# A change to a kernel

A Trainium2 kernel in Tile for eight cores. Each change is traced through the code before it is run; then its result is given, and at the end why.

## The inputs

From the reference program:

~~~python
D_MODEL = 1024
BATCH = 1
SEQ = 2048
DEPTH = 2
CHUNK = 64
HEAD_DIM = 64
ROPE_THETA = 10000.0
EPS = 1e-6
NEG_INF = -1e30
A_Q_HEADS = 8
A_KV_HEADS = 2
A_WINDOW = 128
A_WIN_CHUNKS = A_WINDOW // CHUNK
B_HEADS = 8
B_PREV_CHUNKS = 8
B_MAX_REL = 128
C_HEADS = 8
C_V_DIM = 2 * HEAD_DIM
Q_BLOCK = 128
A_Q = A_Q_HEADS * HEAD_DIM
A_KV = A_KV_HEADS * HEAD_DIM
A_W = A_Q
B_W = B_HEADS * HEAD_DIM
EVEN_IN = A_Q + 2 * A_KV + A_W + 4 * B_W
EVEN_MIX = A_W + B_W
C_QK = C_HEADS * 2 * HEAD_DIM
C_W = C_HEADS * C_V_DIM
ODD_IN = 2 * C_QK + 2 * C_W
N_EVEN = (DEPTH + 1) // 2
N_ODD = DEPTH // 2
EVEN_SIZES = (A_Q, A_KV, A_KV, A_W, B_W, B_W, B_W, B_W)
kernel_name = "chunk_causal_hybrid_swa_relbias_diffattn"
_drawn_inputs = setup_float32
def setup_float32(seed: int = 0) -> dict:
    key = jax.random.key(0)
    ks = jax.random.split(key, 24)
    f32 = jnp.float32
    def gain(k, shape):
        return jnp.ones(shape, f32) + 0.02 * jax.random.normal(k, shape, f32)
    return {
        "x": jax.random.normal(ks[0], (BATCH, SEQ, D_MODEL), f32),
        "ev_norm": gain(ks[1], (N_EVEN, D_MODEL)),
        "ev_w_in": jax.random.normal(ks[2], (N_EVEN, D_MODEL, EVEN_IN), f32) * D_MODEL ** -0.5,
        "ev_w_out": jax.random.normal(ks[3], (N_EVEN, EVEN_MIX, D_MODEL), f32) * EVEN_MIX ** -0.5,
        "ev_a_q_norm": gain(ks[4], (N_EVEN, HEAD_DIM)),
        "ev_a_k_norm": gain(ks[5], (N_EVEN, HEAD_DIM)),
        "ev_a_sinks": jax.random.normal(ks[6], (N_EVEN, A_Q_HEADS), f32),
        "ev_b_q_norm": gain(ks[7], (N_EVEN, HEAD_DIM)),
        "ev_b_k_norm": gain(ks[8], (N_EVEN, HEAD_DIM)),
        "ev_b_rel_bias": 0.5 * jax.random.normal(ks[9], (N_EVEN, B_HEADS, 2 * B_MAX_REL + 1), f32),
        "od_norm": gain(ks[10], (N_ODD, D_MODEL)),
        "od_w_in": jax.random.normal(ks[11], (N_ODD, D_MODEL, ODD_IN), f32) * D_MODEL ** -0.5,
        "od_w_out": jax.random.normal(ks[12], (N_ODD, C_W, D_MODEL), f32) * C_W ** -0.5,
        "od_q_norm": gain(ks[13], (N_ODD, HEAD_DIM)),
        "od_k_norm": gain(ks[14], (N_ODD, HEAD_DIM)),
        "od_lambda_q1": 0.1 * jax.random.normal(ks[15], (N_ODD, HEAD_DIM), f32),
        "od_lambda_k1": 0.1 * jax.random.normal(ks[16], (N_ODD, HEAD_DIM), f32),
        "od_lambda_q2": 0.1 * jax.random.normal(ks[17], (N_ODD, HEAD_DIM), f32),
        "od_lambda_k2": 0.1 * jax.random.normal(ks[18], (N_ODD, HEAD_DIM), f32),
        "od_subln": gain(ks[19], (N_ODD, C_V_DIM)),
    }
def setup_float32(seed=0):
    import zlib
    import numpy as np
    out = dict(_drawn_inputs(seed))
    spreads = {}
    factors = {'ev_norm': 8.0,
     'ev_a_q_norm': 8.0,
     'ev_a_k_norm': 8.0,
     'ev_a_sinks': 8.0,
     'ev_b_q_norm': 8.0,
     'ev_b_k_norm': 8.0,
     'ev_b_rel_bias': 2.875,
     'od_norm': 3.695,
     'od_q_norm': 7.012,
     'od_k_norm': 7.223,
     'od_lambda_q1': 2.692,
     'od_lambda_k1': 3.707,
     'od_lambda_q2': 2.876,
     'od_lambda_k2': 5.849,
     'od_subln': 8.0}
    for name, (base, spread) in spreads.items():
        noise = np.random.default_rng([zlib.crc32(name.encode()), seed]).standard_normal(out[name].shape)
        drawn = base * np.exp(spread * noise) if base else spread * noise
        out[name] = __import__('jax').numpy.asarray(drawn.astype(out[name].dtype))
    for name, factor in factors.items():
        out[name] = (out[name] * factor).astype(out[name].dtype)
    return out
def setup_inputs():
    return {k: jnp.asarray(v).astype(jnp.bfloat16) for k, v in setup_float32(0).items()}
~~~

## The kernel

This version passes the check below.

~~~python
import math
import numpy as np
import concourse.bass as bass
import concourse.tile as tile
from concourse import mybir
from concourse.masks import make_identity
F32 = mybir.dt.float32
F16 = mybir.dt.float16
BF16 = mybir.dt.bfloat16
ACT = mybir.ActivationFunctionType
ALU = mybir.AluOpType
AX = mybir.AxisListType
S, D, P, NT = 2048, 1024, 128, 16
EPS = 1e-6
BIG = 60000.0
GROUPS = [list(range(8))]
EVEN_OFF = dict(aq=0, ak=512, av=640, ag=768, bq=1280, bk=1792, bv=2304, bg=2816)
def input_shard_spec():
    eight = ("core_a", "core_b", "hbm")
    return {
        "ev_a_sinks": (None, eight),
        "ev_b_rel_bias": (None, eight, None),
    }
def _tables():
    inv = 1.0 / (10000.0 ** (np.arange(0, 64, 2, dtype=np.float32) / np.float32(64)))
    ang = np.arange(S, dtype=np.float32)[:, None] * inv[None, :].astype(np.float32)
    cos, sin = np.cos(ang).astype(np.float32), np.sin(ang).astype(np.float32)
    tok = lambda a: np.ascontiguousarray(a.reshape(NT, P, 32).transpose(1, 0, 2))
    ch = np.arange(S) // 64
    oh16 = (ch[None, :] % 16 == np.arange(16)[:, None]).astype(np.float32)
    oh32 = (ch[None, :] == np.arange(32)[:, None]).astype(np.float32)
    qa = np.zeros((16, S), np.float32)
    qb = np.zeros((32, S), np.float32)
    for t in range(NT):
        for cq in (2 * t, 2 * t + 1):
            cols = slice(cq * 64, cq * 64 + 64)
            okA = {(cq - j) % 16 for j in range(3)}
            okB = {(cq - j) % 16 for j in range(9)}
            for j in range(16):
                qa[j, cols] = 0.0 if j in okA else -BIG
                qb[j, cols] = 0.0 if j in okB else -BIG
            for c in range(2 * t - 8, 2 * t - 2):
                qb[16 + c % 16, cols] = 1.0
    qc = np.where(np.arange(32)[:, None] <= ch[None, :], 0.0, -BIG).astype(np.float32)
    auxA = np.stack([qa, oh16 * BIG], 1)
    auxB = np.stack([qb, np.concatenate([oh16 * BIG, oh16], 0)], 1)
    auxC = np.zeros((64, 2, S), np.float32)
    auxC[0, 1] = 1.0
    auxC[1:33] = np.stack([qc, oh32 * BIG], 1)
    return tok(cos), tok(sin), auxA.astype(np.float16), auxB.astype(np.float16), auxC.astype(np.float16)
def kernel(tc, ins, outs):
    nc = tc.nc
    out = outs[0]
    cos_np, sin_np, auxA_np, auxB_np, auxC_np = _tables()
    cos_d = nc.inline_tensor(cos_np, name="cos_tab")
    sin_d = nc.inline_tensor(sin_np, name="sin_tab")
    auxA_d = nc.inline_tensor(auxA_np, name="aux_a")
    auxB_d = nc.inline_tensor(auxB_np, name="aux_b")
    auxC_d = nc.inline_tensor(auxC_np, name="aux_c")
    lam_init = 0.8 - 0.6 * math.exp(-0.3)
    V, A, G, PE = nc.vector, nc.scalar, nc.gpsimd, nc.tensor
    pid = nc.partition_id()
    from contextlib import ExitStack
    with ExitStack() as es:
        es.enter_context(nc.allow_non_contiguous_dma(reason="small gathers"))
        es.enter_context(nc.allow_low_precision(reason="fp16 operands"))
        cst = es.enter_context(tc.tile_pool(name="cst", bufs=1))
        wk = es.enter_context(tc.tile_pool(name="wk", bufs=3))
        sm = es.enter_context(tc.tile_pool(name="sm", bufs=6))
        l1s = ExitStack()
        l1p = l1s.enter_context(tc.tile_pool(name="l1p", bufs=1))
        xo = cst.tile([P, 2, D], BF16, name="xo")
        mhalf = cst.tile([P, 4], F32, name="mhalf")
        V.memset(mhalf[:], -0.5)
        warm = cst.tile([P, 1], F32, name="warm")
        A.activation(warm[:], mhalf[:, 0:1], ACT.Exp)
        g1 = cst.tile([P, D], BF16, name="g1", tag="gd")
        nc.sync.dma_start(out=xo[:, 0, :], in_=ins["x"][0, bass.ds(pid * 128, 128), :])
        A.dma_start(out=g1[:], in_=ins["ev_norm"][0].partition_broadcast(P))
        nc.sync.dma_start(out=xo[:, 1, :], in_=ins["x"][0, bass.ds(pid * 128 + 1024, 128), :])
        def bload(ap1d, n, name, q=G):
            t = cst.tile([P, n], BF16, name=name)
            q.dma_start(out=t[:], in_=ap1d.partition_broadcast(P))
            return t
        gaq = bload(ins["ev_a_q_norm"][0], 64, "gaq")
        gak = bload(ins["ev_a_k_norm"][0], 64, "gak")
        gbq = bload(ins["ev_b_q_norm"][0], 64, "gbq")
        gbk = bload(ins["ev_b_k_norm"][0], 64, "gbk")
        gq2 = bload(ins["od_q_norm"][0], 64, "gq2")
        gk2 = bload(ins["od_k_norm"][0], 64, "gk2")
        cosT = cst.tile([P, NT, 32], F32, name="cosT", tag="yr0")
        sinT = cst.tile([P, NT, 32], F32, name="sinT", tag="yr1")
        nc.sync.dma_start(out=cosT[:], in_=cos_d[:])
        nc.sync.dma_start(out=sinT[:], in_=sin_d[:])
        w1 = cst.tile([P, 8, 512], BF16, name="w1")
        w1v = ins["ev_w_in"][0].rearrange("(k p) n -> p k n", p=P)
        kvh = (pid // 4) * 64
        hq = pid * 64
        secs = [("aq", hq), ("bq", hq), ("ak", kvh), ("bk", hq), ("av", kvh), ("bv", hq), ("ag", hq), ("bg", hq)]
        for j, (nm, off) in enumerate(secs):
            nc.sync.dma_start(out=w1[:, :, j * 64:(j + 1) * 64], in_=w1v[:, :, bass.ds(off + EVEN_OFF[nm], 64)])
        idb = cst.tile([P, P], BF16, name="idb")
        make_identity(nc, idb[:])
        idh = cst.tile([P, P], F16, name="idh")
        V.tensor_copy(idh[:], idb[:])
        QK2 = cst.tile([P, 2, 2, S], F16, name="QK2")
        hT = [cst.tile([P, 1024], F16, name=f"hT{h}") for h in range(2)]
        yT = [cst.tile([P, 8, 128], F16, name=f"yT{h}") for h in range(2)]
        x2 = cst.tile([P, 2, D], F32, name="x2")
        def rms_scale(dst, ssq, inv_n, eps, n):
            t = sm.tile([P, n], F32, name="rms_t", tag=f"rms{n}")
            V.tensor_scalar(t[:], ssq, inv_n, eps, ALU.mult, ALU.add)
            G.tensor_tensor(dst, t[:], mhalf[:, 0:n], ALU.pow)
        def a2a(src, dst):
            with tc.collective(replica_groups=GROUPS, shared_outs=[dst[:]], sems=1) as cc:
                (recv,) = cc.sems
                inc = cc.remote_dma_broadcast_einops(dst[:], src[:], remote_sem=recv, rearrange="R p S c -> S p R c")
                cc.wait_inc(recv, inc, acquire=[dst[:]])
        def gather(src, dst):
            with tc.collective(replica_groups=GROUPS, shared_outs=[dst[:]], sems=1) as cc:
                (recv,) = cc.sems
                inc = cc.remote_dma_broadcast_einops(dst[:], src[:], remote_sem=recv, repeat="R p f -> S p R f")
                cc.wait_inc(recv, inc, acquire=[dst[:]])
        ps_ = es.enter_context(tc.tile_pool(name="ps1", bufs=1, space=bass.MemoryType.PSUM))
        class PS:
            def tile(self, shape, dt, name=None, tag=None):
                tag = tag or name
                return ps_.tile(shape, dt, name=name, tag=tag, bufs={"pj": 2, "S": 2}.get(tag, 1))
        ps = PS()
        hn = {}
        def norm(src, gain, h):
            h16 = wk.tile([P, D], F16, name="h16", bufs=1)
            ss = sm.tile([P, 1], F32, name="ss2")
            A.activation(h16[:], src, ACT.Square, accum_out=ss[:])
            rs = sm.tile([P, 1], F32, name="rs2")
            rms_scale(rs[:], ss[:], 1.0 / D, EPS, 1)
            V.scalar_tensor_tensor(h16[:], src, rs[:], gain[:], ALU.mult, ALU.mult)
            hn[h] = h16
        nsq = {}
        def power(h, n):
            if n == 0:
                nsq[h] = (wk.tile([P, D], F16, name="h16", bufs=1), sm.tile([P, 2], F32, name="ss4"))
            h16, ss = nsq[h]
            c = slice(n * 512, (n + 1) * 512)
            A.activation(h16[:, c], x2[:, h, c], ACT.Square, accum_out=ss[:, n:n + 1])
        def norm_a(h):
            h16, ss = nsq[h]
            st_ = sm.tile([P, 1], F32, name="ss2")
            V.tensor_tensor(st_[:], ss[:, 0:1], ss[:, 1:2], ALU.add)
            rs = sm.tile([P, 1], F32, name="rs2")
            rms_scale(rs[:], st_[:], 1.0 / D, EPS, 1)
            hn[h] = (h16, rs)
        def norm_b(src, gain, h):
            h16, rs = hn[h]
            V.scalar_tensor_tensor(h16[:], src, rs[:], gain[:], ALU.mult, ALU.mult)
            hn[h] = h16
        def spread(h, dst, tag="pt"):
            h16 = hn[h]
            th = ps.tile([P, 8, P], F16, name="thp", tag=tag)
            for k in range(8):
                PE.transpose(th[:, k, :], h16[:, k * P:(k + 1) * P], idh[:])
            A.copy(hT[h][:], th[:].rearrange("p k c -> p (k c)"))
            gather(hT[h], dst)
        hA1 = [cst.tile([P, 8, 1024], F16, name=f"hB{h}", tag=f"xh{h}") for h in range(2)]
        for h in range(2):
            norm(xo[:, h, :], g1, h)
            spread(h, hA1[h])
        QKa = l1p.tile([P, 2, S], F16, name="QKa")
        QKb = l1p.tile([P, 2, S], F16, name="QKb")
        V.memset(QKa[64:128], 0.0)
        V.memset(QKb[0:64], 0.0)
        nc.sync.dma_start(out=QKa[64:80], in_=auxA_d[:])
        nc.sync.dma_start(out=QKb[0:32], in_=auxB_d[:])
        rel = ins["ev_b_rel_bias"]
        T = nc.dram_tensor("rel_ext", [1, 384], BF16)
        r1 = rel[0, 0:1, :]
        nc.sync.dma_start(out=T[0:1, 0:256], in_=r1[:, 1:257])
        nc.sync.dma_start(out=T[0, 256:383].unsqueeze(1), in_=r1[0, 256:257].partition_broadcast(127))
        biasn = l1p.tile([P, 256], BF16, name="biasn")
        hk = wk.tile([P, 256], BF16, name="hk", tag="th", bufs=2)
        nc.sync.dma_start(out=hk[:], in_=bass.AP(T[:].tensor, 0, [[1, P], [1, 256]]))
        V.tensor_copy(biasn[:], hk[:, ::-1])
        cfb = cst.tile([P, 1], BF16, name="cfb")
        V.memset(cfb[:], 1.0)
        nc.sync.dma_start(out=cfb[16:32], in_=r1[0, 256:257].partition_broadcast(16))
        V.tensor_scalar(QKb[0:32, 0, :], QKb[0:32, 0, :], cfb[0:32], None, ALU.mult)
        sinkb = cst.tile([P, 1], BF16, name="sinkb")
        nc.sync.dma_start(out=sinkb[:], in_=ins["ev_a_sinks"][0].partition_broadcast(P))
        sink = cst.tile([P, 1], F32, name="sink")
        V.tensor_copy(sink[:], sinkb[:])
        nsk = cst.tile([P, 2], F32, name="nsk")
        V.memset(nsk[:], 3.0e38)
        V.tensor_scalar(nsk[:, 0:1], sinkb[:], -1.0, None, ALU.mult)
        def rope_tables(gq, gk, nm, pool):
            g = cst.tile([P, 2, 64], F32, name="gt" + nm)
            gn = cst.tile([P, 2, 64], F32, name="gn" + nm)
            V.tensor_scalar(g[:, 0, :], gq[:], 0.125, None, ALU.mult)
            V.tensor_copy(g[:, 1, :], gk[:])
            V.tensor_scalar(gn[:, :, 0:32], g[:, :, 32:64], -1.0, None, ALU.mult)
            V.tensor_copy(gn[:, :, 32:64], g[:, :, 0:32])
            c = pool.tile([P, NT, 2, 64], F32, name="C" + nm)
            s = pool.tile([P, NT, 2, 64], F32, name="Sn" + nm)
            for j in range(2):
                for tab, gg, dst in ((cosT, g, c), (sinT, gn, s)):
                    V.tensor_tensor(
                        dst[:, :, j, :].rearrange("p t (h d) -> p t h d", h=2),
                        tab[:].unsqueeze(2).to_broadcast([P, NT, 2, 32]),
                        gg[:, j, :].rearrange("p (h d) -> p h d", h=2).unsqueeze(1).to_broadcast([P, NT, 2, 32]),
                        ALU.mult)
            return c, s
        C1, S1 = rope_tables(gaq, gak, "1", l1p)
        gb = cst.tile([P, 2, 64], F32, name="gb")
        V.tensor_scalar(gb[:, 0, :], gbq[:], 0.125, None, ALU.mult)
        V.tensor_copy(gb[:, 1, :], gbk[:])
        w2 = cst.tile([P, 8, 512], BF16, name="w2")
        w2v = ins["od_w_in"][0].rearrange("(k p) n -> p k n", p=P)
        for j in range(4):
            nc.sync.dma_start(out=w2[:, :, j * 128:(j + 1) * 128], in_=w2v[:, :, bass.ds(pid * 128 + j * 1024, 128)])
        wo1 = cst.tile([P, 8, D], BF16, name="wo1", tag="wo")
        nc.sync.dma_start(out=wo1[0:64], in_=ins["ev_w_out"][0, 0:512, :].rearrange("(r p) n -> p r n", p=64))
        nc.sync.dma_start(out=wo1[64:128], in_=ins["ev_w_out"][0, 512:1024, :].rearrange("(r p) n -> p r n", p=64))
        g2 = cst.tile([P, D], BF16, name="g2", tag="gd")
        nc.sync.dma_start(out=g2[:], in_=ins["od_norm"][0].partition_broadcast(P))
        sub = bload(ins["od_subln"][0], 128, "sub", nc.sync)
        for m in range(2):
            nc.sync.dma_start(out=QK2[0:64, m], in_=auxC_d[:])
        subs = cst.tile([P, 128], F32, name="subs")
        V.tensor_scalar(subs[:], sub[:], 0.5 * (1.0 - lam_init), None, ALU.mult)
        lqs = [bload(ins["od_lambda_" + n][0], 64, "l" + n, nc.sync) for n in ("q1", "k1", "q2", "k2")]
        lsum = cst.tile([P, 2], F32, name="lsum")
        ltmp = cst.tile([P, 64], F32, name="ltmp")
        for j in range(2):
            V.tensor_tensor(ltmp[:], lqs[2 * j][:], lqs[2 * j + 1][:], ALU.mult)
            V.tensor_reduce(lsum[:, j:j + 1], ltmp[:], AX.X, ALU.add)
        lexp = cst.tile([P, 2], F32, name="lexp")
        A.activation(lexp[:], lsum[:], ACT.Exp)
        nlam = cst.tile([P, 1], F32, name="nlam")
        V.tensor_tensor(nlam[:], lexp[:, 1:2], lexp[:, 0:1], ALU.subtract)
        V.tensor_scalar(nlam[:], nlam[:], -lam_init, None, ALU.add)
        yr = [cst.tile([P, 8, 128], F16, name=f"yr{h}", tag=f"yr{h}") for h in range(2)]
        V1 = l1p.tile([P, NT, 128], F16, name="V1")
        V2 = cst.tile([P, NT, 130], F16, name="V2")
        V.memset(V2[:, :, 128:130], 1.0)
        SG = cst.tile([P, NT, 128], F16, name="SG")
        hA = [cst.tile([P, 8, 1024], F16, name=f"hA{h}", tag=f"xh{h}") for h in range(2)]
        def qk_norm(pj, eps):
            sq = wk.tile([P, 256], F32, name="sq", bufs=2)
            A.activation(sq[:], pj[:, 0:256], ACT.Square)
            ss = sm.tile([P, 4], F32, name="ss")
            V.tensor_reduce(ss[:], sq[:].rearrange("p (g d) -> p g d", g=4), AX.X, ALU.add)
            rs = sm.tile([P, 4], F32, name="rs")
            rms_scale(rs[:], ss[:], 1.0 / 64, eps, 4)
            qn = wk.tile([P, 4, 64], F32, name="qn", bufs=2)
            V.tensor_tensor(qn[:], pj[:, 0:256].rearrange("p (g d) -> p g d", g=4),
                            rs[:].unsqueeze(2).to_broadcast([P, 4, 64]), ALU.mult)
            return qn
        def put_qk(ps, qk16, dlo, dhi, t):
            tq = ps.tile([P, 2, P], F16, name="tq", tag="x")
            for j in range(2):
                PE.transpose(tq[:, j, :], qk16[:, j * 128:(j + 1) * 128], idh[:])
            c = slice(t * P, (t + 1) * P)
            V.tensor_copy(dlo[0:64, :, c], tq[0:64])
            A.copy(dhi[64:128, :, c], tq[64:128])
        st = {}
        rt2 = []
        dr = {}
        def live(t):
            return 0 <= t < NT
        def project1(t, ks):
            if not live(t):
                return
            if ks[0] == 0:
                st[t] = dict(pj=ps.tile([P, 512], F32, name="pj"))
            pj = st[t]["pj"]
            for k in ks:
                PE.matmul(pj[:], hA1[t // 8][:, t % 8, k * P:(k + 1) * P], w1[:, k, :], start=(k == 0), stop=(k == 7))
        def squares1(t):
            if not live(t):
                return
            d = st[t]
            d["sq"] = wk.tile([P, 256], F32, name="sq", bufs=2)
            A.activation(d["sq"][:], d["pj"][:, 0:256], ACT.Square)
        def gates1(t):
            if not live(t):
                return
            d = st[t]
            A.activation(V1[:, t, :], d["pj"][:, 256:384], ACT.Copy, scale=0.5)
            d["th"] = wk.tile([P, 128], F32, name="th", bufs=2)
            A.activation(d["th"][:], d["pj"][:, 384:512], ACT.Tanh, scale=0.5)
            ss = sm.tile([P, 4], F32, name="ss")
            V.tensor_reduce(ss[:], d["sq"][:].rearrange("p (g d) -> p g d", g=4), AX.X, ALU.add)
            d["rs"] = sm.tile([P, 4], F32, name="rs")
            rms_scale(d["rs"][:], ss[:], 1.0 / 64, EPS, 4)
        def swish1(t):
            if not live(t):
                return
            d = st[t]
            d["sg"] = wk.tile([P, 128], F32, name="sg", bufs=6)
            V.scalar_tensor_tensor(d["sg"][:], d["th"][:], 1.0, d["pj"][:, 384:512], ALU.add, ALU.mult)
        def rotate1(t):
            if not live(t):
                return
            d = st[t]
            qn = wk.tile([P, 4, 64], F32, name="qn", bufs=2)
            V.tensor_tensor(qn[:], d["pj"][:, 0:256].rearrange("p (g d) -> p g d", g=4),
                            d["rs"][:].unsqueeze(2).to_broadcast([P, 4, 64]), ALU.mult)
            qk16 = wk.tile([P, 2, 2, 64], F16, name="qk16")
            q4 = qn[:].rearrange("p (a b) d -> p a b d", a=2)
            G.tensor_tensor(qk16[:, :, 1, :], q4[:, :, 1, :], gb[:], ALU.mult)
            t1 = wk.tile([P, 2, 64], F32, name="t1", bufs=2)
            t2 = wk.tile([P, 2, 64], F32, name="t2", bufs=2)
            G.tensor_tensor(t1[:], q4[:, :, 0, :], C1[:, t], ALU.mult)
            for h in range(2):
                G.tensor_tensor(t2[:, :, h * 32:h * 32 + 32], q4[:, :, 0, 32 - h * 32:64 - h * 32],
                                S1[:, t, :, h * 32:h * 32 + 32], ALU.mult)
            G.tensor_tensor(qk16[:, :, 0, :], t1[:], t2[:], ALU.add)
            d["qk"] = qk16
        def turn1(t):
            if live(t):
                put_qk(ps, st[t]["qk"][:].rearrange("p a b d -> p (a b d)"), QKa, QKb, t)
        def geom1(t):
            n0 = max(0, t - 1)
            nn = (t + 1 - n0) * P
            f0 = max(0, t - 4)
            nf = max(0, (t - 1 - f0)) * P
            return n0, nn, f0, nf, 256 - nn, 512 - nn, 512 + nf
        def score1(t):
            if not live(t):
                return
            n0, nn, f0, nf, a0, b0, b1 = geom1(t)
            Sx = ps.tile([P, 1024], F32, name="Sx", tag="S")
            q = slice(t * P, (t + 1) * P)
            PE.matmul(Sx[:, a0:256], QKa[:, 0, q], QKa[:, 1, n0 * P:(t + 1) * P], start=True, stop=True)
            PE.matmul(Sx[:, b0:512], QKb[:, 0, q], QKb[:, 1, n0 * P:(t + 1) * P], start=True, stop=False)
            PE.matmul(Sx[:, b0:512], idb[:], biasn[:, 256 - nn:256], start=False, stop=True)
            if nf:
                PE.matmul(Sx[:, 512:b1], QKb[:, 0, q], QKb[:, 1, f0 * P:f0 * P + nf], start=True, stop=True)
            st[t]["S"] = Sx
        def peaks1(t):
            if not live(t):
                return
            n0, nn, f0, nf, a0, b0, b1 = geom1(t)
            Sx = st[t]["S"]
            nm = sm.tile([P, 2], F32, name="nm")
            V.tensor_reduce(nm[:, 0:1], Sx[:, a0:256], AX.X, ALU.max, negate=True)
            V.tensor_reduce(nm[:, 1:2], Sx[:, b0:b1], AX.X, ALU.max, negate=True)
            V.tensor_tensor(nm[:], nm[:], nsk[:], ALU.min)
            st[t]["nm"] = nm
        def exps1(t):
            if not live(t):
                return
            n0, nn, f0, nf, a0, b0, b1 = geom1(t)
            d = st[t]
            Sx, nm = d["S"], d["nm"]
            d["p"] = p = wk.tile([P, 1024], F16, name="p1", bufs=2)
            d["l"] = l = sm.tile([P, 2], F32, name="l")
            d["es"] = es = sm.tile([P, 1], F32, name="es")
            A.activation(p[:, a0:256], Sx[:, a0:256], ACT.Exp, bias=nm[:, 0:1], accum_out=l[:, 0:1])
            A.activation(p[:, b0:b1], Sx[:, b0:b1], ACT.Exp, bias=nm[:, 1:2], accum_out=l[:, 1:2])
            A.activation(es[:], sink[:], ACT.Exp, bias=nm[:, 0:1])
        def sums1(t):
            if not live(t):
                return
            d = st[t]
            V.tensor_tensor(d["l"][:, 0:1], d["l"][:, 0:1], d["es"][:], ALU.add)
            d["r"] = sm.tile([P, 2], F32, name="r")
            V.reciprocal(d["r"][:], d["l"][:])
        def flip1(t):
            if not live(t):
                return
            n0, nn, f0, nf, a0, b0, b1 = geom1(t)
            d = st[t]
            cols = [a0 + i * P for i in range(nn // P)] + [b0 + i * P for i in range(nn // P)] + [512 + i * P for i in range(nf // P)]
            d["pt"] = ps.tile([P, 8, P], F16, name="pt")
            for i, c in enumerate(cols):
                PE.transpose(d["pt"][:, i, :], d["p"][:, c:c + P], idh[:])
        def land1(t):
            if not live(t) or "pts" in st[t]:
                return
            n0, nn, f0, nf, a0, b0, b1 = geom1(t)
            n = 2 * (nn // P) + nf // P
            d = st[t]
            d["pts"] = wk.tile([P, 8, P], F16, name="pts", bufs=2)
            A.copy(d["pts"][:, 0:n, :], d["pt"][:, 0:n, :])
        def mix1(t):
            if not live(t):
                return
            n0, nn, f0, nf, a0, b0, b1 = geom1(t)
            d = st[t]
            kts = [n0 + i for i in range(nn // P)] * 2 + [f0 + i for i in range(nf // P)]
            na, n = nn // P, len(kts)
            o = ps.tile([P, 128], F32, name="o", tag="x")
            for i in range(n):
                lo = 0 if i < na else 64
                PE.matmul(o[:, lo:lo + 64], d["pts"][:, i, :], V1[:, kts[i], lo:lo + 64],
                          start=(i == 0 or i == na), stop=(i == na - 1 or i == n - 1))
            d["y"] = y = wk.tile([P, 128], F16, name="y1")
            for j in range(2):
                c = slice(j * 64, j * 64 + 64)
                V.scalar_tensor_tensor(y[:, c], o[:, c], d["r"][:, j:j + 1], d["sg"][:, c], ALU.mult, ALU.mult)
        def tail1(t):
            if not live(t):
                return
            y = st.pop(t)["y"]
            ty = ps.tile([P, P], F16, name="ty", tag="x")
            PE.transpose(ty[:], y[:], idh[:])
            dr[t] = ty
        def drop1(t):
            if live(t):
                V.tensor_copy(yT[t // 8][:, t % 8, :], dr.pop(t)[:])
        pos = {}
        def out1(h, n, tag):
            pos[h, n] = po = ps.tile([P, 512], F32, name="po", tag=tag)
            c = slice(n * 512, (n + 1) * 512)
            for k in range(8):
                PE.matmul(po[:], yr[h][:, k, :], wo1[:, k, c], start=(k == 0), stop=(k == 7))
        def add1(h, n):
            c = slice(n * 512, (n + 1) * 512)
            V.tensor_tensor(x2[:, h, c], pos.pop((h, n))[:], xo[:, h, c], ALU.add)
        def project2(t, ks):
            if not live(t):
                return
            if ks[0] == 0:
                st[t] = dict(pj=ps.tile([P, 512], F32, name="pj", tag=("pj", "pj", "pt")[t % 3] if t < 8 else "S"))
            pj = st[t]["pj"]
            for k in ks:
                PE.matmul(pj[:], hA[t // 8][:, t % 8, k * P:(k + 1) * P], w2[:, k, :], start=(k == 0), stop=(k == 7))
        def gates2(t):
            if not live(t):
                return
            d = st[t]
            sq = wk.tile([P, 256], F32, name="sq", bufs=2)
            A.activation(sq[:], d["pj"][:, 0:256], ACT.Square)
            A.copy(V2[:, t, 0:128], d["pj"][:, 256:384])
            th = wk.tile([P, 128], F32, name="th", bufs=2)
            A.activation(th[:], d["pj"][:, 384:512], ACT.Tanh, scale=0.5)
            ss = sm.tile([P, 4], F32, name="ss")
            V.tensor_reduce(ss[:], sq[:].rearrange("p (g d) -> p g d", g=4), AX.X, ALU.add)
            d["rs"] = sm.tile([P, 4], F32, name="rs")
            rms_scale(d["rs"][:], ss[:], 1.0 / 64, EPS, 4)
            sg = wk.tile([P, 128], F32, name="sg", bufs=6)
            V.scalar_tensor_tensor(sg[:], th[:], 1.0, d["pj"][:, 384:512], ALU.add, ALU.mult)
            V.tensor_tensor(SG[:, t, :], sg[:], subs[:], ALU.mult)
        def rotate2(t):
            if t not in st or "qk" in st[t]:
                return
            C2, S2 = rt2
            d = st[t]
            qn = wk.tile([P, 4, 64], F32, name="qn", bufs=2)
            V.tensor_tensor(qn[:], d["pj"][:, 0:256].rearrange("p (g d) -> p g d", g=4),
                            d["rs"][:].unsqueeze(2).to_broadcast([P, 4, 64]), ALU.mult)
            q4 = qn[:].rearrange("p (a b) d -> p a b d", a=2)
            t1 = wk.tile([P, 2, 2, 64], F32, name="u1", tag="t1", bufs=2)
            t2 = wk.tile([P, 2, 2, 64], F32, name="u2", tag="t2", bufs=2)
            bc = lambda a, n: a.unsqueeze(2).to_broadcast([P, 2, 2, n])
            for hh, E in ((0, G), (1, V)):
                E.tensor_tensor(t2[:, :, :, hh * 32:hh * 32 + 32], q4[:, :, :, 32 - hh * 32:64 - hh * 32],
                                bc(S2[:, t, :, hh * 32:hh * 32 + 32], 32), ALU.mult)
            V.tensor_tensor(t1[:], q4, bc(C2[:, t], 64), ALU.mult)
            qk16 = wk.tile([P, 256], F16, name="qk16b", tag="qk16")
            G.tensor_tensor(qk16[:], t1[:].rearrange("p a b d -> p (a b d)"), t2[:].rearrange("p a b d -> p (a b d)"), ALU.add)
            d["qk"] = qk16
        def turn2(t):
            if t not in st or "qk" not in st[t]:
                return
            qk16 = st.pop(t)["qk"]
            tq = ps.tile([P, 2, P], F16, name="tq", tag="x" if t < 8 else "pj")
            for j in range(2):
                PE.transpose(tq[:, j, :], qk16[:, j * 128:(j + 1) * 128], idh[:])
            c = slice(t * P, (t + 1) * P)
            for m in range(2):
                A.copy(QK2[64:128, m, :, c], tq[m * 64:m * 64 + 64])
        def regain(h, tags):
            for n in range(2):
                out1(h, n, tags[n])
                add1(h, n)
                power(h, n)
            norm_a(h)
        def step1(s):
            land1(s - 5)
            gates1(s - 1)
            project1(s, (0, 1, 2))
            drop1(s - 6)
            if s == 13:
                a2a(yT[0], yr[0])
            sums1(s - 5)
            turn1(s - 2)
            swish1(s - 1)
            exps1(s - 4)
            if s == 15:
                norm_b(x2[:, 0, :], g2, 0)
            project1(s, (3, 4))
            score1(s - 3)
            rotate1(s - 1)
            mix1(s - 5)
            peaks1(s - 3)
            if s == 15:
                spread(0, hA[0])
            project1(s, (5, 6, 7))
            squares1(s)
            flip1(s - 4)
            tail1(s - 5)
            if s == 14:
                land1(s - 4)
                regain(0, ("S", "pt"))
        rt2.extend(rope_tables(gq2, gk2, "2", cst))
        def step2(s_):
            project2(s_, (0, 1, 2, 3, 4, 5, 6))
            turn2(s_ - 3)
            project2(s_, (7,))
            gates2(s_)
            rotate2(s_ - 1)
        es.enter_context(tc.manual_schedule(engines={mybir.EngineType.PE, mybir.EngineType.Activation, mybir.EngineType.DVE, mybir.EngineType.Pool}))
        for s_ in range(NT + 5):
            step1(s_)
            if s_ == NT + 3:
                project2(0, tuple(range(8)))
        drop1(NT - 1)
        a2a(yT[1], yr[1])
        gates2(0)
        step2(1)
        step2(2)
        regain(1, ("S", "S"))
        l1s.close()
        wo2 = cst.tile([P, 8, D], BF16, name="wo2", tag="wo")
        nc.sync.dma_start(out=wo2[:], in_=ins["od_w_out"][0].rearrange("(r p) n -> p r n", p=P))
        l2p = es.enter_context(tc.tile_pool(name="l2p", bufs=1, reuse_waits="tile"))
        wc = es.enter_context(tc.tile_pool(name="wc", bufs=2, reuse_waits="tile"))
        yT2 = [l2p.tile([P, 8, 128], F16, name=f"zT{h}") for h in range(2)]
        yr2 = [l2p.tile([P, 8, 128], F16, name=f"zr{h}") for h in range(2)]
        fin = [l2p.tile([P, D], BF16, name=f"fin{h}") for h in range(2)]
        s2 = {}
        def unit_list(i):
            return [(i, k0, min(i + 1, k0 + 4)) for k0 in range(0, i + 1, 4)]
        def scores2(u):
            i, k0, k1 = u
            d = s2.setdefault(i, {})
            w = (k1 - k0) * P
            q = slice(i * P, (i + 1) * P)
            d["S"] = Sx = ps.tile([P, 2, 512], F32, name="Sa", tag="S")
            for m in range(2):
                PE.matmul(Sx[:, m, 0:w], QK2[:, m, 0, q], QK2[:, m, 1, k0 * P:k1 * P], start=True, stop=True)
        def peaks2(u):
            i, k0, k1 = u
            d = s2[i]
            w = (k1 - k0) * P
            n = i // 4 + 1
            if k0 == 0:
                d["nm16"] = sm.tile([P, 2], F16, name="nm16")
                if n > 1:
                    d["nm"] = sm.tile([P, 2, 4], F32, name="nm2")
            dst = d["nm"][:, :, k0 // 4] if n > 1 else d["nm16"][:]
            V.tensor_reduce(dst, d["S"][:, :, 0:w], AX.X, ALU.max, negate=True)
            if k1 == i + 1 and n > 1:
                V.tensor_reduce(d["nm16"][:], d["nm"][:, :, 0:n], AX.X, ALU.min)
        def row2(i):
            d = s2[i]
            for m in range(2):
                PE.matmul(d["S"][0:1, 0, m * P:(m + 1) * P], d["nm16"][:, m:m + 1], idh[:], start=True, stop=True)
        def seat2(i):
            A.copy(QK2[0:1, :, 0, i * P:(i + 1) * P], s2[i].pop("S")[0:1, 0, 0:256].rearrange("p (m c) -> p m c", m=2))
        def flip2(u, m):
            i, k0, k1 = u
            q = slice(i * P, (i + 1) * P)
            St = ps.tile([P, 4, P], F32, name="St", tag="pj")
            for k in range(k0, k1):
                PE.matmul(St[:, k - k0, :], QK2[:, m, 1, k * P:(k + 1) * P], QK2[:, m, 0, q], start=True, stop=True)
            pm = wc.tile([P, 4, P], F16, name="pm", bufs=6)
            A.activation(pm[:, 0:k1 - k0], St[:, 0:k1 - k0], ACT.Exp)
            return pm
        def mix2(u, m, pm):
            i, k0, k1 = u
            d = s2[i]
            if "o" not in d:
                d["o"] = ps.tile([P, 260], F32, name="o", tag=("x", "pt")[rank[i] % 2])
            for k in range(k0, k1):
                PE.matmul(d["o"][:, m * 130:m * 130 + 129], pm[:, k - k0, :], V2[:, k, 0:129],
                          start=(k == 0 and m == 0), stop=(k == i and m == 1))
        def blend2(i):
            d = s2[i]
            o = d["o"]
            w = sm.tile([P, 4], F32, name="w2s")
            A.activation(w[:, 0:1], o[:, 128:129], ACT.Copy, scale=nlam[:])
            A.copy(w[:, 1:2], o[:, 258:259])
            A.activation(w[:, 2:3], o[:, 128:129], ACT.Copy, scale=math.sqrt(EPS))
            t2 = wc.tile([P, 128], F32, name="t2b", bufs=2)
            A.activation(t2[:], o[:, 130:258], ACT.Copy, scale=w[:, 0:1])
            A.activation(w[:, 3:4], w[:, 2:3], ACT.Square, scale=w[:, 1:2])
            d["w"], d["t2"] = w, t2
        def join2(i):
            d = s2[i]
            d["oc"] = oc = wc.tile([P, 128], F32, name="oc", bufs=3)
            V.scalar_tensor_tensor(oc[:], d["o"][:, 0:128], d["w"][:, 1:2], d["t2"][:], ALU.mult, ALU.add)
            d["ep"] = d["w"][:, 3:4]
        def scale2(i):
            d = s2[i]
            jk = wc.tile([P, 128], F32, name="jk", bufs=1)
            ss = sm.tile([P, 1], F32, name="sso")
            A.activation(jk[:], d["oc"][:], ACT.Square, accum_out=ss[:])
            d["og"] = og = wc.tile([P, 128], F32, name="og", bufs=2)
            G.tensor_tensor(og[:], d["oc"][:], SG[:, i, :], ALU.mult)
            t = sm.tile([P, 1], F32, name="rst")
            G.tensor_scalar(t[:], ss[:], 1.0 / 128, d["ep"], ALU.mult, ALU.add)
            rs = sm.tile([P, 1], F32, name="rso")
            G.tensor_tensor(rs[:], t[:], mhalf[:, 0:1], ALU.pow)
            d["f"] = rs
        def shape2(i):
            d = s2[i]
            d["y"] = y = wc.tile([P, 128], F16, name="y2", bufs=6)
            G.tensor_scalar(y[:], d["og"][:], d["f"][:], None, ALU.mult)
        def tail2(grp):
            ty = ps.tile([P, 4, P], F16, name="ty2", tag="pj")
            for n, i in enumerate(grp):
                PE.transpose(ty[:, n, :], s2.pop(i)["y"][:], idh[:])
            s2["ty", grp] = ty
        def drop2(grp):
            i = grp[0]
            A.copy(yT2[i // 8][:, i % 8:i % 8 + len(grp), :], s2.pop(("ty", grp))[:, 0:len(grp)])
        fa = [cst.tile([P, 2, 8, 512], BF16, name=f"fa{h}", tag=f"xh{h}") for h in range(2)]
        po2 = {}
        def out2(h, n, ks):
            c = slice(n * 512, (n + 1) * 512)
            if ks[0] == 0:
                seat(asked)
                po2[h, n] = ps.tile([P, 512], F32, name="po2", tag="S")
            po = po2[h, n]
            for k in ks:
                PE.matmul(po[:], yr2[h][:, k, :], wo2[:, k, c], start=(k == 0), stop=(k == 7))
            if ks[-1] == 7:
                V.tensor_tensor(fin[h][:, c], po[:], x2[:, h, c], ALU.add)
        def deliver(h, n):
            c = slice(n * 512, (n + 1) * 512)
            gather(fin[h][:, c], fa[h][:, n])
            ov = out[0, h * 1024:(h + 1) * 1024, c].rearrange("(r p) d -> p r d", p=P)
            nc.sync.dma_start(out=ov, in_=fa[h][:, n])
        order = list(range(NT))
        rank = {i: n for n, i in enumerate(order)}
        clans = [(0, 1, 2, 3), (4, 5, 6, 7), (8, 9, 10, 11), (12, 13, 14), (15,)]
        units = [u for i in order for u in unit_list(i)]
        NU = len(units)
        AHEAD = 6
        plan = {}
        def at_tick(j, kind, f, *a):
            plan.setdefault((j, kind), []).append((f, a))
        def fire(j, kind):
            for f, a in plan.pop((j, kind), []):
                f(*a)
        LO, HI = (0, 1, 2, 3), (4, 5, 6, 7)
        def arrive(j, grp):
            drop2(grp)
            if 7 in grp:
                a2a(yT2[0], yr2[0])
                for n in range(2):
                    at_tick(j + 4 + 3 * n, "pe", out2, 0, n, LO)
                    at_tick(j + 5 + 3 * n, "pe", out2, 0, n, HI)
                    at_tick(j + 6 + 3 * n, "pe", deliver, 0, n)
            if grp == clans[-1]:
                a2a(yT2[1], yr2[1])
                for n in range(2):
                    out2(1, n, LO + HI)
                    deliver(1, n)
        rows, asked = [], 0
        def seat(upto):
            while rows and rows[0][0] <= upto:
                i = rows.pop(0)[1]
                row2(i)
                seat2(i)
        def ask(n=1):
            nonlocal asked
            for _ in range(min(n, NU - asked)):
                seat(asked - 2)
                u = units[asked]
                scores2(u)
                peaks2(u)
                if u[2] == u[0] + 1:
                    rows.append((asked, u[0]))
                asked += 1
        step2(3)
        norm_b(x2[:, 1, :], g2, 1)
        step2(4)
        spread(1, hA[1], "S")
        for s_ in range(5, 8):
            step2(s_)
            ask()
        for s_ in range(8, 11):
            rotate2(7)
            turn2(s_ - 3)
            ask(3)
        seat(asked)
        sown = {3: (8,), 4: (9,), 5: (10,), 6: (11,), 7: (12, 13), 8: (14, 15)}
        j, held = 0, None
        while j < NU or held or plan:
            now = []
            fire(j, "join")
            assert j >= NU or units[j][0] not in [r[1] for r in rows]
            for m in range(2):
                if j < NU:
                    now.append(flip2(units[j], m))
                if held:
                    mix2(held[0], m, held[1][m])
                if m == 0:
                    seat(asked - 2 if asked < NU else asked)
            fire(j, "pe")
            fire(j, "act")
            for s_ in sown.get(j, ()):
                step2(s_)
            if 9 <= j <= 11:
                rotate2(NT - 1)
                turn2(j + 4)
                ask(3)
            elif j > 11:
                ask()
            fire(j, "dve")
            if held and held[0][2] == held[0][0] + 1:
                i = held[0][0]
                at_tick(j + 1, "join", blend2, i)
                at_tick(j + 1, "join", join2, i)
                at_tick(j + 2, "act", scale2, i)
                at_tick(j + 2, "dve", shape2, i)
                for grp in clans:
                    if i == max(grp, key=lambda t: rank[t]):
                        at_tick(j + 4, "pe", tail2, grp)
                        at_tick(j + 4, "act", arrive, j + 4, grp)
            held = (units[j], now) if j < NU else None
            j += 1
~~~

## The check

Each version is built for the chip and then run in the instruction-level simulator with its race detector on. The run must end, and the outputs must be finite and agree with the reference within bounds. A version can fail by a data race, a semaphore race, a deadlock, NaN or inf, wrong values, a read of memory that it has not written, or a refusal by the build. The simulator fills memory that was never written with NaN and refuses most reads of bytes that still belong to an earlier tile. Tile gives a tile its slot at its first write; tiles of one tag take their slots in the order in which the code first writes them, while other ready work may be reordered; a deadlock over slots is found when the kernel is built.

## Change 1, to the kernel above

~~~diff
--- before.py
+++ after.py
@@ -121,7 +121,8 @@
                 (recv,) = cc.sems
                 inc = cc.remote_dma_broadcast_einops(dst[:], src[:], remote_sem=recv, repeat="R p f -> S p R f")
                 cc.wait_inc(recv, inc, acquire=[dst[:]])
-        ps_ = es.enter_context(tc.tile_pool(name="ps1", bufs=1, space=bass.MemoryType.PSUM))
+        pst = ExitStack()
+        ps_ = pst.enter_context(tc.tile_pool(name="ps1", bufs=1, space=bass.MemoryType.PSUM))
         class PS:
             def tile(self, shape, dt, name=None, tag=None):
                 tag = tag or name
@@ -421,7 +422,7 @@
             if not live(t):
                 return
             if ks[0] == 0:
-                st[t] = dict(pj=ps.tile([P, 512], F32, name="pj", tag=("pj", "pj", "pt")[t % 3] if t < 8 else "S"))
+                st[t] = dict(pj=ps.tile([P, 512], F32, name="pj", tag="S"))
             pj = st[t]["pj"]
             for k in ks:
                 PE.matmul(pj[:], hA[t // 8][:, t % 8, k * P:(k + 1) * P], w2[:, k, :], start=(k == 0), stop=(k == 7))
@@ -464,7 +465,8 @@
             if t not in st or "qk" not in st[t]:
                 return
             qk16 = st.pop(t)["qk"]
-            tq = ps.tile([P, 2, P], F16, name="tq", tag="x" if t < 8 else "pj")
+            turned.add(t)
+            tq = ps.tile([P, 2, P], F16, name="tq", tag="x" if t < 5 else "pj")
             for j in range(2):
                 PE.transpose(tq[:, j, :], qk16[:, j * 128:(j + 1) * 128], idh[:])
             c = slice(t * P, (t + 1) * P)
@@ -503,6 +505,7 @@
             if s == 14:
                 land1(s - 4)
                 regain(0, ("S", "pt"))
+        turned = set()
         rt2.extend(rope_tables(gq2, gk2, "2", cst))
         def step2(s_):
             project2(s_, (0, 1, 2, 3, 4, 5, 6))
@@ -513,15 +516,19 @@
         es.enter_context(tc.manual_schedule(engines={mybir.EngineType.PE, mybir.EngineType.Activation, mybir.EngineType.DVE, mybir.EngineType.Pool}))
         for s_ in range(NT + 5):
             step1(s_)
-            if s_ == NT + 3:
-                project2(0, tuple(range(8)))
         drop1(NT - 1)
         a2a(yT[1], yr[1])
-        gates2(0)
-        step2(1)
-        step2(2)
+        pst.close()
+        l1s.close()
+        ps2_ = es.enter_context(tc.tile_pool(name="ps2", bufs=1, space=bass.MemoryType.PSUM, reuse_waits="tile"))
+        class PS2:
+            def tile(self, shape, dt, name=None, tag=None):
+                tag = tag or name
+                return ps2_.tile(shape, dt, name=name, tag=tag, bufs={"S": 4, "pj": 2}.get(tag, 1))
+        ps = PS2()
+        for s_ in range(3):
+            step2(s_)
         regain(1, ("S", "S"))
-        l1s.close()
         wo2 = cst.tile([P, 8, D], BF16, name="wo2", tag="wo")
         nc.sync.dma_start(out=wo2[:], in_=ins["od_w_out"][0].rearrange("(r p) n -> p r n", p=P))
         l2p = es.enter_context(tc.tile_pool(name="l2p", bufs=1, reuse_waits="tile"))
@@ -532,33 +539,30 @@
         s2 = {}
         def unit_list(i):
             return [(i, k0, min(i + 1, k0 + 4)) for k0 in range(0, i + 1, 4)]
-        def scores2(u):
-            i, k0, k1 = u
+        def score2(i, k0):
             d = s2.setdefault(i, {})
+            k1 = min(i + 1, k0 + 2)
             w = (k1 - k0) * P
+            n = i // 2 + 1
             q = slice(i * P, (i + 1) * P)
-            d["S"] = Sx = ps.tile([P, 2, 512], F32, name="Sa", tag="S")
+            Sx = ps.tile([P, 2, 256], F32, name="Sa", tag="S")
             for m in range(2):
                 PE.matmul(Sx[:, m, 0:w], QK2[:, m, 0, q], QK2[:, m, 1, k0 * P:k1 * P], start=True, stop=True)
-        def peaks2(u):
-            i, k0, k1 = u
-            d = s2[i]
-            w = (k1 - k0) * P
-            n = i // 4 + 1
             if k0 == 0:
                 d["nm16"] = sm.tile([P, 2], F16, name="nm16")
                 if n > 1:
-                    d["nm"] = sm.tile([P, 2, 4], F32, name="nm2")
-            dst = d["nm"][:, :, k0 // 4] if n > 1 else d["nm16"][:]
-            V.tensor_reduce(dst, d["S"][:, :, 0:w], AX.X, ALU.max, negate=True)
+                    d["nm"] = sm.tile([P, 2, 8], F32, name="nm2")
+            dst = d["nm"][:, :, k0 // 2] if n > 1 else d["nm16"][:]
+            V.tensor_reduce(dst, Sx[:, :, 0:w], AX.X, ALU.max, negate=True)
             if k1 == i + 1 and n > 1:
                 V.tensor_reduce(d["nm16"][:], d["nm"][:, :, 0:n], AX.X, ALU.min)
-        def row2(i):
+        def seat2(i):
             d = s2[i]
+            row = ps.tile([P, 2, P], F32, name="row", tag="S")
             for m in range(2):
-                PE.matmul(d["S"][0:1, 0, m * P:(m + 1) * P], d["nm16"][:, m:m + 1], idh[:], start=True, stop=True)
-        def seat2(i):
-            A.copy(QK2[0:1, :, 0, i * P:(i + 1) * P], s2[i].pop("S")[0:1, 0, 0:256].rearrange("p (m c) -> p m c", m=2))
+                PE.matmul(row[0:1, m, :], d["nm16"][:, m:m + 1], idh[:], start=True, stop=True)
+            A.copy(QK2[0:1, :, 0, i * P:(i + 1) * P], row[0:1])
+            d["seated"] = True
         def flip2(u, m):
             i, k0, k1 = u
             q = slice(i * P, (i + 1) * P)
@@ -621,7 +625,6 @@
         def out2(h, n, ks):
             c = slice(n * 512, (n + 1) * 512)
             if ks[0] == 0:
-                seat(asked)
                 po2[h, n] = ps.tile([P, 512], F32, name="po2", tag="S")
             po = po2[h, n]
             for k in ks:
@@ -659,67 +662,66 @@
                 for n in range(2):
                     out2(1, n, LO + HI)
                     deliver(1, n)
-        rows, asked = [], 0
-        def seat(upto):
-            while rows and rows[0][0] <= upto:
-                i = rows.pop(0)[1]
-                row2(i)
-                seat2(i)
-        def ask(n=1):
-            nonlocal asked
-            for _ in range(min(n, NU - asked)):
-                seat(asked - 2)
-                u = units[asked]
-                scores2(u)
-                peaks2(u)
-                if u[2] == u[0] + 1:
-                    rows.append((asked, u[0]))
-                asked += 1
+        subs2 = [(i, k0) for i in order for k0 in range(0, i + 1, 2)]
+        todo, wait = [], []
+        for n, (i, k0) in enumerate(subs2):
+            todo.append((score2, i, k0))
+            wait = [(c - 1, t) for c, t in wait]
+            if k0 + 2 > i:
+                wait.append((2, i))
+            while wait and (wait[0][0] <= 0 or n == len(subs2) - 1):
+                todo.append((seat2, wait.pop(0)[1]))
+        def ask(n):
+            for _ in range(n):
+                if not todo or (todo[0][0] is score2 and todo[0][1] not in turned):
+                    return
+                f, *a = todo.pop(0)
+                f(*a)
         step2(3)
         norm_b(x2[:, 1, :], g2, 1)
+        ask(2)
         step2(4)
         spread(1, hA[1], "S")
+        ask(1)
         for s_ in range(5, 8):
             step2(s_)
-            ask()
-        for s_ in range(8, 11):
-            rotate2(7)
-            turn2(s_ - 3)
-            ask(3)
-        seat(asked)
-        sown = {3: (8,), 4: (9,), 5: (10,), 6: (11,), 7: (12, 13), 8: (14, 15)}
-        j, held = 0, None
+            ask(2)
+        START = 3
+        j, held, t, nxt = 0, None, 0, 8
         while j < NU or held or plan:
-            now = []
-            fire(j, "join")
-            assert j >= NU or units[j][0] not in [r[1] for r in rows]
+            now, u = [], None
+            fire(t, "join")
+            if j < NU and s2.get(units[j][0], {}).get("seated"):
+                u = units[j]
+                j += 1
             for m in range(2):
-                if j < NU:
-                    now.append(flip2(units[j], m))
+                if u:
+                    now.append(flip2(u, m))
                 if held:
                     mix2(held[0], m, held[1][m])
-                if m == 0:
-                    seat(asked - 2 if asked < NU else asked)
-            fire(j, "pe")
-            fire(j, "act")
-            for s_ in sown.get(j, ()):
-                step2(s_)
-            if 9 <= j <= 11:
-                rotate2(NT - 1)
-                turn2(j + 4)
-                ask(3)
-            elif j > 11:
-                ask()
-            fire(j, "dve")
+            fire(t, "pe")
+            fire(t, "act")
+            if t < START:
+                rotate2(7)
+                turn2(5 + t)
+            elif nxt < NT + 3:
+                if nxt < NT:
+                    step2(nxt)
+                else:
+                    rotate2(NT - 1)
+                    turn2(nxt - 3)
+                nxt += 1
+            ask(2 if nxt < NT else 3)
+            fire(t, "dve")
             if held and held[0][2] == held[0][0] + 1:
                 i = held[0][0]
-                at_tick(j + 1, "join", blend2, i)
-                at_tick(j + 1, "join", join2, i)
-                at_tick(j + 2, "act", scale2, i)
-                at_tick(j + 2, "dve", shape2, i)
+                at_tick(t + 1, "join", blend2, i)
+                at_tick(t + 1, "join", join2, i)
+                at_tick(t + 2, "act", scale2, i)
+                at_tick(t + 2, "dve", shape2, i)
                 for grp in clans:
                     if i == max(grp, key=lambda t: rank[t]):
-                        at_tick(j + 4, "pe", tail2, grp)
-                        at_tick(j + 4, "act", arrive, j + 4, grp)
-            held = (units[j], now) if j < NU else None
-            j += 1
+                        at_tick(t + 4, "pe", tail2, grp)
+                        at_tick(t + 4, "act", arrive, t + 4, grp)
+            held = (u, now) if u else None
+            t += 1
~~~

### Trace

1. Hunks, in order.
 - The PSUM pool `ps1` moves from `es` to its own stack `pst`.
 - `project2` always uses tag `"S"`; before, it rotated `pj/pj/pt`, then `S`.
 - `turn2` records `turned.add(t)` and takes tag `x` for t<5, else `pj`.
 - `turned = set()` is added.
 - The early `project2(0)` goes. `pst` and `l1s` close after `a2a(yT[1], yr[1])`, and `ps2` opens with `S`: 4, `pj`: 2, others 1. `step2(0..2)` then `regain(1)` follow.
 - `scores2/peaks2/row2` become `score2` (two key tiles at a time, `Sa` [P,2,256]) and `seat2` (own tile `row`). `nm2` grows to [P,2,8].
 - `out2` loses `seat(asked)`.
 - A `todo` queue replaces `rows/asked`, and the tick loop runs on `t` with `j` gated by `seated`.

2. PSUM size of `ps2`. `Sa` is 2·256·4 = 2048 B, one bank. The other `S` tiles are `pj` 2048, `po` 2048, `thp` 8·128·2 = 2048, `po2` 2048 and `row` 1024. `pj` holds `St` (2048), `ty2` (1024) and `tq` (512). `x` and `pt` hold `o` (1040) or `tq`. The sum is 4+2+1+1 = 8 banks, exactly the eight that exist. `ps1` was 2+2·2+1+1 = 8 and must be closed first; `pst.close()` precedes the new pool.

3. Do any `ps1` tiles or `l1p` tiles have users after the close? The last step1 is s=20: `tail1(15)` pops `st[15]`, and `drop1(NT - 1)` reads its `ty`. `QKa`, `QKb`, `V1`, `C1`, `S1` and `biasn` are named only in step1 helpers, while `rt2` was allocated from `cst`. Closing order is `pst` then `l1s`, the reverse of opening. The new pool carries `reuse_waits="tile"`, as `l2p` does, so the old banks are reused behind tracked waits.

4. Name binding. `ps = PS2()` rebinds the kernel's local, which `project2`, `turn2`, `out1`, `spread` and `flip2` read through their closure. `turned` is assigned before the first `turn2`. `rows`, `asked` and `seat` have no remaining reader, since `out2` lost its call.

5. Two groups in one bank: `Sa` runs m=0 then m=1, each `start=True, stop=True`. The Trainium skill's PSUM page says such a start clears bits of the bank and quadrants, not data. Neither group accumulates later, so the m=0 values survive. `row` is the same, with columns 0:128 and 128:256.

6. Values of the maxima. For i=15, k0 = 0,2,…,14, so `k0 // 2` is 0..7 and n = 8, matching [P,2,8]. For i=1, k0=0, k1=2, n=1, and the reduce goes directly to `nm16`. For i=2, k0=0 gives w=256 and k0=2 gives w=128; slots 0 and 1 are written and `nm[:, :, 0:2]` is reduced by min. No unwritten column is read.

7. The `todo` order. (0,0) pushes wait (2,0). (1,0) gives [(1,0),(2,1)]. (2,0) lowers the first to 0, so `seat2(0)` follows it. (2,2) lets `seat2(1)` go and pushes (2,2). At the last sub-unit everything left is flushed. Each `seat2(i)` follows all `score2(i, ·)`, so scoring still sees row 0 of the query plane as the zero loaded from `auxC`. At most about three `nm16` are live against `sm`'s six.

8. Are keys present when scored? `ask` stops unless `todo[0][1]` is in `turned`. After step2(3), turned={0}: `ask(2)` runs only (0,0). After step2(4), `ask(1)` runs (1,0). Step 5 turns 2: (2,0), `seat2(0)`. Step 6 turns 3: (2,2), `seat2(1)`. Step 7 turns 4: (3,0),(3,2). Tiles are turned in order, so every key up to i exists, and `V2`/`SG` of the same tile came earlier from `gates2`.

9. Tick loop. t=0: unit (0,0,1) is seated, then `rotate2(7)`, `turn2(5)`. t=1,2 turn 6 and 7. t=3 runs `step2(8)`, whose `turn2(5)` returns because 5 was popped, and `rotate2(7)` also returns. t=10 runs `step2(15)`. t=11..13 run `rotate2(15)` and turn 13, 14, 15. When a unit is not seated, `u` is None and `held` becomes None; `todo` still drains, so `j` reaches NU. `plan` keys are in `t`, and `arrive` receives `t + 4`, the tick at which it fires.

10. Can the `S` tag lock? The risky case is `pj(s)`: it is released by `rotate2(s)`, whose VectorE code comes after `gates2(s+1)`, which needs `project2(s+1)`. So `pj(s+1)` must not need that slot. Counting even as strict rotation: steps 2–3 have `pj2`, two `po`, `pj3`, four slots. Steps 4–5 have `pj4`, `thp`, `Sa`, `pj5`, four. Steps 5–6 have `pj5`, `Sa`, `row`, `pj6`. In ticks 3–10, `ask(2)` gives `pj(s)`, two, `pj(s+1)`: four. At t=10 `nxt` becomes 16, so `ask(3)` fills the other three, and `rotate2(15)` at t=11 precedes the next allocation. It never reaches a fifth.

11. Does `out2` join that window? Unit index 11 ends i=7, so it is held no earlier than t=12, the arrival is at t≥16, and `out2` at t≥20, after the last `project2` at t=10. `po2` spans one `ask(3)`: four slots again, and its second half is issued before the next `ask`.

12. `pj` tag: `St` for m=0 and m=1, `ty2`, `tq`. Each is followed in the code by its ScalarE reader (`Exp`, `drop2`, the copies) before the tile two later is needed. `ty2` from "pe" is read in "act", ahead of the step's `tq`.

13. `x` and `pt`. `tq` of t=0..4 uses `x`, last in step 7; o(0) takes `x` at t=1, after its copies. o(i) alternates. o(i) is joined at the start of the tick after its last mix, and o(i+2) starts at least two ticks after that mix.

14. `seat2` operands: `row[0:1]` is [1,2,128] against `QK2[0:1, :, 0, cols]`, the same shape, on ScalarE, which may read PSUM. `flip2` on TensorE reads those cells under Tile's tracked dependency and is also issued after `seated`. Other rings: `qk16` (3) has `turn2(s-3)` before `rotate2(s-1)`; `pm` (6) is emptied a tick later; `y2` (6) meets clans of four with `tail2` at T+4, as before. `nm2` adds 32 B in six slots.

15. Weighing. The riskiest access is the `S` rotation of step 10, where exactly four tiles fit around the `gates2(s+1)`/`rotate2(s)` inversion; `bufs={"S": 4, "pj": 2}` with `ask(2 if nxt < NT else 3)` closes it. The remaining doubt is the builder's handling of the PSUM pool handover. A pass is expected.

Verdict before the run: it passes the check (chance of passing: 82 in 100).

### Result

The version passed the check.

## Why change 1 passed

A near version deadlocked:

~~~text
concourse.bass_interp.DeadlockException: Deadlock detected!
Tile tq_2021 (needed by I-2022, InstMatmult from kernel.py::471) is waiting for a slot of tag 'x' of pool 'ps2' (bufs=1); all of that tag's slots are held by o_2013.
If the tiles on a line above must be live at the same time, raise bufs= for their tag or give some of them another tag.
Core 0, ins I-2023, InstMatmult from kernel.py::471 deadlocked waiting for instruction I-2022, InstMatmult from kernel.py::471 to start in instruction I-2023
Core 0, ins I-2024, InstTensorCopy from kernel.py::474 deadlocked waiting for instruction I-2023, InstMatmult from kernel.py::471 to complete in instruction I-2024
[cut]
~~~

From that version to this one:

~~~diff
--- before.py
+++ after.py
@@ -467,5 +467,5 @@
             qk16 = st.pop(t)["qk"]
             turned.add(t)
-            tq = ps.tile([P, 2, P], F16, name="tq", tag="x" if t < 8 else "pj")
+            tq = ps.tile([P, 2, P], F16, name="tq", tag="x" if t < 5 else "pj")
             for j in range(2):
                 PE.transpose(tq[:, j, :], qk16[:, j * 128:(j + 1) * 128], idh[:])
~~~

The change could most easily have broken at tag `x`, which has one slot in `ps2`. `turn2(5)`, `turn2(6)` and `turn2(7)` now run inside ticks 0 to 2 (`turn2(5 + t)`). `mix2` first writes `o` for i=0 at tick 1, with tag `("x", "pt")[rank[i] % 2]`, so `x`. Its last readers, `blend2(0)` and `join2(0)`, are planned for tick 2 (`at_tick(t + 1, "join", ...)`). `turn2(6)` comes between them, in tick 1.

In the near version its `tq` also takes `x` (`t < 8`). It waits for `o`, while its `A.copy` stands before `blend2(0)` on ScalarE, whose order `tc.manual_schedule` fixes as written. The message names exactly this holder: `tq_2021` waits for `x`, held by `o_2013`. That the tile is t=6, and the rest of the cycle, is likely: the output is cut.

The line `tag="x" if t < 5 else "pj"` removes it. At tick 1 the two `St` tiles of `pj` already have their `Exp` queued ahead of the copy. Tiles 0 to 4 turn by step 7, before any `o`. In the kernel before the change `t < 8` was safe because `turn2(5)` to `turn2(7)` ran before the tick loop.

The deciding rule comes from the code and the message: a slot's next tile must not precede, on an engine that `tc.manual_schedule` keeps in order, its holder's last reader.

On a chip. No chip run of this version is shown, and a pass in the simulator leaves that open.

The trace in hindsight. The forecast was right. Step 13 decided it, with the tick order of step 9: "`tq` of t=0..4 uses `x`, last in step 7; o(0) takes `x` at t=1". It did not follow t=5 to 7, which step 12 covers through `pj`.

Step 3 is false in "named only in step1 helpers": setup lines also name these tiles, as `V.memset(QKa[64:128], 0.0)` and the `biasn` copy do. All of them precede the close, so the conclusion holds. The other counts stand on recounting: eight banks, four `S` tiles in each window, `out2` at t≥20.

The simulator pass settles step 15's doubt about the handover from `ps1` to `ps2` for the checker.

To carry over. When a change moves work into a loop whose tiles share a one-slot tag, look for each new tile that falls between the holder's first write and its last queued reader, and check that no engine that `tc.manual_schedule` keeps in order must serve the new tile first.
